# A change to a kernel

A Trainium2 kernel in raw Bass. Each change is traced through the code before it is run; then its result is given, and at the end why.

## The inputs

From the reference program:

~~~python
D_MODEL = 1024
BATCH = 1
SEQ = 256
DEPTH = 2
CHUNK = 64
EXPAND = 2
D_INNER = EXPAND * D_MODEL
POOL_WINDOWS = (2, 4, 8, 16)
N_POOL_GROUPS = len(POOL_WINDOWS)
POOL_GROUP = D_INNER // N_POOL_GROUPS
HGRN_HEAD_DIM = 128
HGRN_HEADS = D_INNER // HGRN_HEAD_DIM
N_MIXERS = 2
N_POOL_LAYERS = (DEPTH + 1) // 2
N_HGRN_LAYERS = DEPTH // 2
EPS = 1e-6
DEPTH_2 = 1
GRID_W = 64
CTX_LEN = 256
HEAD_DIM = 64
ATT_W = D_MODEL // 2
NA_HEADS = ATT_W // HEAD_DIM
NA_ROWS_MAX = 8
NA_COLS = 16
NA_QCOLS = 16
SG_W = D_MODEL // 4
SG_GROUPS = 4
SG_CHUNK = 128
CV_W = D_MODEL // 4
CV_GROUPS = 4
CV_KERNEL = 31
MIX_W = ATT_W + SG_W + CV_W
N_IN = 3 * ATT_W + 2 * SG_W + 2 * CV_W
D_FF = 256 * ((8 * D_MODEL // 3 + 255) // 256)
FFN_KERNEL = 3
NEG_INF = -1e30
_drawn_inputs = setup_inputs
def setup_inputs(seed=0):
    out = dict(first_inputs(seed))
    for name, value in second_inputs(seed + 1).items():
        if name != "x":
            out[name + "_2"] = value
    return out
def setup_inputs(seed=0):
    import zlib
    import numpy as np
    out = dict(_drawn_inputs(seed))
    spreads = {}
    factors = {'norm1_g_2': 5.311,
     'na_rpb_2': 8.0,
     'sg_norm_g_2': 8.0,
     'sg_norm_b_2': 24.314,
     'sg_b_2': 4.881,
     'cv_b_2': 64.0,
     'cv_norm_g_2': 57.764,
     'cv_norm_b_2': 180.524,
     'norm2_g_2': 3.556,
     'ffn_conv_b_2': 23.274}
    for name, (base, spread) in spreads.items():
        noise = np.random.default_rng([zlib.crc32(name.encode()), seed]).standard_normal(out[name].shape)
        drawn = base * np.exp(spread * noise) if base else spread * noise
        out[name] = __import__('jax').numpy.asarray(drawn.astype(out[name].dtype))
    for name, factor in factors.items():
        out[name] = (out[name] * factor).astype(out[name].dtype)
    return out
~~~

## The kernel

This version passes the check below. Parts that the changes do not touch are left out, as marked.

~~~python
from contextlib import ExitStack, contextmanager
import concourse.bass as bass
from concourse import mybir
P = 128
TOK = 256
D = 1024
KD = D // P
INNER = 2048
KI = INNER // P
HEADS = KI
ATT = 512
NA_HEADS = 8
DFF = 2816
KF = DFF // P
GRID = 64
TAPS = 31
SLAB = 4096
EPS = 1e-6
# ... lines 19 to 22 left out
I32 = mybir.dt.int32
# ... lines 24 to 27 left out
class Signal:
    def __init__(self, nc, stack, name):
        self.sem = stack.enter_context(nc.semaphore(name))
# ... lines 31 to 33 left out
    def on(self, instruction, k=1):
        instruction.then_inc(self.sem, k)
        self.count += k
        return (self.sem, self.offset + self.count)
# ... lines 38 to 41 left out
def _build(nc, h, out, stack):
    pe, act, dve, pool, sp = nc.tensor, nc.scalar, nc.vector, nc.gpsimd, nc.sync
    stack.enter_context(nc.allow_non_contiguous_dma(reason="short rows of parameters"))
    base = (nc.sbuf_base + 63) // 64 * 64
    top = [base]
    def at(offset, name, shape, dt=F32):
        return nc.alloc_sbuf_tensor_at(name, [P] + shape, dt, offset=offset)
# ... lines 49 to 53 left out
    def fixed(name, shape, dt=F32):
        t = at(top[0], name, shape, dt)
        top[0] += size(shape, dt)
        return t
    class Region:
        def __init__(self, nbytes):
# ... lines 60 to 62 left out
            self.next = self.start
        def restart(self, skip=0):
            self.next = self.start + skip
        def new(self, name, shape, dt=F32):
            t = at(self.next, name, shape, dt)
            self.next += size(shape, dt)
            assert self.next <= self.end, (name, self.next - self.end)
            return t
    raw = [fixed(f"raw{j}", [SLAB]) for j in range(2)]
    w_hi = [fixed(f"w_hi{j}", [SLAB], F32R) for j in range(2)]
    w_lo = [fixed(f"w_lo{j}", [SLAB], F32R) for j in range(2)]
    XT = fixed("XT", [KD, TOK])
    XH = fixed("XH", [KD, TOK], F32R)
    XL = fixed("XL", [KD, TOK], F32R)
    ident = fixed("ident", [P])
    ones = fixed("ones", [P])
    block64 = fixed("block64", [P])
    sel8 = fixed("sel8", [15])
    table = [fixed(f"table{n}", [w]) for n, w in enumerate((128, 116, 88))]
    mod = fixed("mod", [48])
    mod_ctx = fixed("mod_ctx", [16])
    silu_c = fixed("silu_c", [16])
    lb = fixed("lb", [4, KI])
    gain = fixed("gain", [4, KD])
# ... lines 87 to 92 stand in the diff
    rR = Region(nc.sbuf_usable_end - top[0])
    acc = [stack.enter_context(nc.psum_tensor(f"acc{b}", [P, 512], F32)) for b in range(4)]
    misc = [stack.enter_context(nc.psum_tensor(f"misc{b}", [P, 512], F32)) for b in range(4)]
    def sig(name):
        return Signal(nc, stack, name)
    raw_in = [sig(f"raw_in{j}") for j in range(2)]
# ... lines 99 to 102 left out
    acc_free = [sig(f"acc_free{b}") for b in range(4)]
    V, A, G, T = (sig(n) for n in ("vector_step", "scalar_step", "pool_step", "tensor_step"))
    step_of = {V: dve, A: act, G: pool, T: pe}
    chains = (V, A, G, T)
    def wait(eng, *tokens):
        for t in tokens:
            if t is not None:
                eng.wait_ge(t[0], t[1])
    def v(f, *after, **k):
        wait(dve, *after)
        return V.on(f())
    def a(f, *after):
        wait(act, *after)
        return A.on(f())
    def g(f, *after):
        wait(pool, *after)
        return G.on(f())
    def latest(chain):
        return (chain.sem, chain.offset + chain.count)
# ... lines 122 to 124 left out
        before = [c.count for c in chains]
# ... lines 126 to 135 left out
    def view(t, offset, *dims):
        whole = t[:, :] if len(t.shape) == 2 else t[:, :, :]
        return bass.AP(whole.tensor, offset, [list(whole.ap[0])] + [list(d) for d in dims])
    def load(pair, j, src, first=False):
        if not first:
            for done in (lo_done, lo_pool):
                sp.wait_ge(done.sem, 2 * pair + j + 1)
# ... lines 143 to 145 left out
        for part in parts:
            wide = part.shape[2]
            sp.dma_start(dst[:, :, c:c + wide], part).then_inc(raw_in[j].sem, 64 * wide // n)
            c += wide
    def split(pair, j, tiles_before, width=SLAB):
# ... lines 151 to 153 left out
        half, part = width // 2, width // 8 * 3
        for c in (slice(0, half), slice(half, width)):
            act.activation(w_hi[j][:, c], raw[j][:, c], ACT.Copy).then_inc(hi_done.sem, 1)
        for eng, halves_done, c, done in ((pool, 1, slice(0, part), lo_pool), (dve, 2, slice(part, width), lo_done)):
            eng.wait_ge(hi_done.sem, 4 * pair + 2 * j + halves_done)
            eng.tensor_tensor(w_lo[j][:, c], raw[j][:, c], w_hi[j][:, c].bitcast(F32),
                              ALU.subtract).then_inc(done.sem, 1)
# ... lines 161 to 163 left out
    def slab_ready(pair, j):
        for done in (lo_done, lo_pool):
            pe.wait_ge(done.sem, 2 * pair + j + 3)
    def project(q, b, w, cols, X, K):
        pe.wait_ge(acc_free[b].sem, q + 1)
# ... lines 169 to 175 left out
    def project_tokens(q, b, w, cols, width, X, K, half, at_col=0, first=True, last=True):
        if first:
            pe.wait_ge(acc_free[b].sem, q + 1)
# ... lines 179 to 189 left out
    def freed(q, b, instruction):
        instruction.then_inc(acc_free[b].sem, 1)
        return (acc_free[b].sem, q + 2)
# ... lines 193 to 218 left out
        return w_down[:, :, bass.ds(n * P, P)]
    s_x, s_par, s_ctx, s_row, s_pad, s_bias, s_scr = (sig(n) for n in (
        "x_in", "parameters_in", "context_in", "rows_in", "padded_in", "bias_in", "scratch_out"))
    s_ada = [sig(f"ada_in{n}") for n in range(2)]
    rM.restart()
    x_tok = rM.new("x_tok", [2, D])
# ... lines 225 to 236 stand in the diff
    for n, names in enumerate((
            ("norm_g", "pool_scale", "hgrn_lower_bounds", "hgrn_norm_g", "final_g", "c_2", "c_ctx_2",
             "norm1_g_2", "norm2_g_2", "final_norm_g_2"),
            ("ada_b_2", "cv_w_2", "cv_b_2", "cv_norm_g_2", "cv_norm_b_2"),
            ("ffn_conv_w_2", "ffn_conv_b_2"))):
        r = 0
        for name in names:
            src = h[name]
            s = src.shape
# ... lines 246 to 253 stand in the diff
    def param(name, i=0, n=1):
        t, r, k = place[name]
        if isinstance(i, int):
            return table[t][:, r + i:r + i + n]
        return table[t][:, bass.ds(i + r, n)]
    one = g(lambda: pool.memset(ident[:, :], 0.0))
    ident_ok = g(lambda: pool.affine_select(out=ident[:, :], in_=ident[:, :], compare_op=ALU.not_equal, fill=1.0,
                                            base=0, pattern=[[-1, P]], channel_multiplier=1), one)
    ones_ok = v(lambda: dve.memset(ones[:, :], 1.0))
    v(lambda: dve.memset(block64[:, :], 0.0))
    z = v(lambda: dve.memset(sel8[:, :], 0.0))
# ... lines 265 to 270 stand in the diff
    pool.sem_inc(lo_pool.sem, 2)
    m1 = g(lambda: pool.memset(mask_f[:, :, :], 1.0))
    for l in range(7):
        B = 1 << l
        mk = mask_f[:, l, :].rearrange("p (n b) -> p n b", b=B)
        t1 = g(lambda: pool.affine_select(out=mk, in_=mk, compare_op=ALU.is_ge, fill=0.0, base=0,
# ... lines 277 to 284 stand in the diff
            bb = band[:, n, c0:c1]
            b2 = g(lambda: pool.affine_select(out=bb, in_=bb, compare_op=ALU.is_ge, fill=0.0, base=0,
# ... lines 287 to 315 stand in the diff
            t = T.on(m)
# ... lines 317 to 324 stand in the diff
    v(lambda: dve.tensor_tensor(lb[:, 0, :], r0, lb[:, 2, :], ALU.subtract), t)
    t = v(lambda: dve.tensor_tensor(lb[:, 1, :], r1, lb[:, 2, :], ALU.subtract))
    t = a(lambda: act.activation(lb[:, 0:2, :], lb[:, 0:2, :], ACT.Exp, bias=0.0), t)
    t = v(lambda: dve.tensor_tensor(lb[:, 2, :], lb[:, 0, :], lb[:, 1, :], ALU.add), t)
    t = v(lambda: dve.reciprocal(lb[:, 2, :], lb[:, 2, :]), t)
    v(lambda: dve.tensor_tensor(lb[:, 3, :], lb[:, 0, :], lb[:, 2, :], ALU.mult), t)
    t = v(lambda: dve.tensor_tensor(lb[:, 1, :], lb[:, 1, :], lb[:, 2, :], ALU.mult), t)
    t = v(lambda: dve.tensor_tensor(lb[:, 0, :], lb[:, 3, :], lb[:, 1, :], ALU.add), t)
# ... lines 333 to 362 stand in the diff
    sg = at(rM.start + KI * TOK * 4, "sg", [4, TOK])
    rM.restart()
    MH = rM.new("MH", [KF, TOK], F32R)
    ML = rM.new("ML", [KF, TOK], F32R)
    def ada_load(chunk, n, *after):
# ... lines 368 to 370 left out
    def ada(chunk, turn, context):
        read = []
        for n in range(2):
            dve.wait_ge(s_ada[n].sem, 16 * turn + 16)
            for kk in range(4):
                k = 4 * n + kk
                for who in range(1 + context):
                    w, o = ada_raw[n][:, kk, :], ada_acc[:, who, :]
                    s = silu_c[:, 8 * who + k:8 * who + k + 1]
                    if k == 0:
                        t = v(lambda: dve.tensor_scalar(o, w, s, None, ALU.mult), latest(T))
                        summed = [t, t]
                    else:
                        t = v(lambda: dve.scalar_tensor_tensor(out=o, in0=w, scalar=s, in1=o, op0=ALU.mult,
                                                               op1=ALU.add), summed[who])
                    summed[who] = t
            read.append(t)
        return read
    def ada_sum(context, *after):
        wait(pe, *after)
        for who in range(1 + context):
            for n in range(4):
                m = pe.matmul(misc[1][:, 4 * who + n:4 * who + n + 1], ada_acc[:, who, n * P:n * P + P],
                              ones[:, 0:1], start=True, stop=True)
        return T.on(m)
    def ada_store(chunk, context, summed):
        t = summed
        tb, r, _ = place["ada_b_2"]
        for who in range(1 + context):
            dst = (mod, mod_ctx)[who]
            d, bias = dst[:, bass.ds(chunk * 4, 4)], table[tb][:, bass.ds(chunk * 4 + r, 4)]
            t = v(lambda: dve.tensor_tensor(d, misc[1][:, 4 * who:4 * who + 4], bias, ALU.add), t)
    W8 = [weights(j, 8) for j in range(2)]
    W4 = [weights(j, 4, n=512) for j in range(2)]
    W16 = [weights(j, 16) for j in range(2)]
    W22 = [weights(j, KF, n=P) for j in range(2)]
# ... lines 407 to 413 stand in the diff
        for n, src in enumerate((pool_in(grp, 0), pool_in(grp, 1), pool_grp(grp))):
            u = 3 * e + n
            load(3 * i + u // 2, u % 2, src)
        step = [(3 * i + (3 * e + n) // 2, (e + n) % 2) for n in range(3)]
        ahead = [(3 * i + (3 * e + n + 2) // 2, (e + n) % 2) for n in range(3)]
        for b in range(2):
            ada_load(grp, b, latest(V))
        slab_ready(*step[0])
        for b in range(4):
            project_tokens(q, b, W8[step[0][1]], (b // 2) * 256, 256, X, KD, b % 2)
        read = ada(grp, turn, True)
        wait(act, latest(T))
        for b in range(4):
            complete(act, q, b)
            f = (b // 2) * 256
            freed(q, b, act.activation(v_tok[:, b % 2, f:f + 256], acc[b][:, 0:256], ACT.Copy))
# ... lines 430 to 432 left out
        for b in range(4):
            project(q + 1, b, W8[step[1][1]], b * P, X, KD)
            for f in ((0, 1), (2, 3), (), ())[b]:
                wait(pe, *((acc_free[n].sem, q + 2) for n in (2 * (f // 2), 2 * (f // 2) + 1)))
                o = misc[2 + f // 2][:, (f % 2) * TOK:(f % 2) * TOK + TOK]
                pe.matmul(o, v_tok[:, 0, f * P:f * P + P], band[:, bass.ds(grp, 1), 0:TOK],
                          start=True, stop=False)
                m = pe.matmul(o[:, P:TOK], v_tok[:, 1, f * P:f * P + P], band[:, bass.ds(grp, 1), TOK:384],
                              start=False, stop=True)
                if f % 2:
                    pools.append(T.on(m))
# ... lines 444 to 464 left out
        rounded = []
        for b in range(5):
            if b < 4:
                wait(dve, (acc_free[b].sem, q + 3))
                complete(dve, q + 2, b)
                t = freed(q + 2, b, dve.scalar_tensor_tensor(
                    out=sg[:, b, :], in0=acc[b][:, 0:TOK], scalar=param("pool_scale", 4 * grp + b, 1),
                    in1=sg[:, b, :], op0=ALU.mult, op1=ALU.mult))
                rounded.append(a(lambda: act.activation(MH[:, bass.ds(4 * grp + b, 1), :], sg[:, b, :], ACT.Copy), t))
            if b > 0:
                n = bass.ds(4 * grp + b - 1, 1)
                m_ok = v(lambda: dve.tensor_tensor(ML[:, n, :], sg[:, b - 1, :], MH[:, n, :].bitcast(F32),
                                                   ALU.subtract), rounded[b - 1])
        split(*ahead[2], 4 * q + 12)
        ada_store(8 + grp, False, summed)
    with loop(2, V=66, A=12, T=8) as i:
        pool_group(i, 0)
        pool_group(i, 1)
    m_ok = latest(V)
    pair, q = 6, 12
    def out_projection(pair, q, w, gate=None, between=None, **per):
        with loop(2, **per) as i:
            for j in range(2):
# ... lines 488 to 490 left out
                for n in range(2):
                    b = 2 * j + n
                    project(q + i, b, W16[j], n * P, (MH, ML), KI)
                    complete(dve, q + i, b)
                    x = XT[:, bass.ds(4 * i + b, 1), :]
                    freed(q + i, b, dve.tensor_tensor(x, acc[b][:, 0:TOK], x, ALU.add))
# ... lines 497 to 503 stand in the diff
            ada_load(4 + n, b, latest(V))
# ... lines 505 to 519 stand in the diff
    QK = [rM.new(f"QK{j}", [2, TOK]) for j in range(2)]
    DD = [rM.new(f"DD{j}", [2, TOK]) for j in range(2)]
    AT = [rM.new(f"AT{j}", [3, P]) for j in range(2)]
    VT = rM.new("VT", [2, 2 * P])
    sigma = rM.new("sigma", [2, TOK])
    gsig = rM.new("gsig", [2, TOK])
# ... lines 526 to 536 stand in the diff
        for n in range(2):
            pe.matmul(misc[0][:, n * P:n * P + P], kk[:, n * P:n * P + P], qq[:, n * P:n * P + P],
                      start=True, stop=True)
        col = 2 * P
        for l in range(7):
            B = 1 << l
            for n in range(2):
                bank, c = divmod(col, 512)
                lhs = kk[:, n * P:n * P + P] if l == 0 else KQ[:, 2 * l, n * P:n * P + P]
                rhs = view(KQ, (2 * l + 1) * TOK + n * P + B, (2 * B, 64 // B), (1, B))
                o = misc[bank][:, c:c + 64].rearrange("p (n b) -> p n b", b=B)
                pe.matmul(o, lhs, rhs, start=True, stop=True)
                col += 64
        bank, c = divmod(col, 512)
        return T.on(pe.matmul(misc[bank][:, c:c + P], KQ[:, 14, 0:P], KQ[:, 15, P:TOK], start=True, stop=True))
    def score_copies(j):
        md = view(mask_diag, 0, (0, 2), (1, P))
        t = v(lambda: dve.copy_predicated(AT[j][:, 0:3:2, :], md, misc[0][:, 0:2 * P].rearrange("p (n t) -> p n t", n=2)))
        col = 2 * P
        for l in range(7):
            B = 1 << l
            bank, c = divmod(col, 512)
            dims = [(2 * B, 64 // B), (1, B)]
            o = view(AT[j], B, (2 * P, 2), *dims)
            m = view(mask_level, l * 64, (0, 2), (B, 64 // B), (1, B))
            d = misc[bank][:, c:c + P].rearrange("p (n m b) -> p n m b", n=2, b=B)
# ... lines 563 to 565 left out
        bank, c = divmod(col, 512)
        return v(lambda: dve.tensor_copy(AT[j][:, 1, :], misc[bank][:, c:c + P]), t)
# ... lines 568 to 572 left out
    def levels(j, ready):
        for l in range(LEVELS):
            B = 1 << l
            dims = [(2 * B, P // B), (TOK + B, 2), (1, B)]
            src, dec, o = view(QK[j], 0, *dims), view(DD[j], 0, *dims), view(KQ, l * 2 * TOK, *dims)
            made = v(lambda: dve.tensor_tensor(o, src, dec, ALU.mult), ready)
            if l < LEVELS - 1:
                other = view(DD[j], TOK + 2 * B - 1, (2 * B, P // B), (-B, 2), (0, B))
                ready = v(lambda: dve.tensor_tensor(dec, dec, other, ALU.mult))
        return made
    def head(i, j, q0, pair0):
# ... lines 584 to 593 left out
        if j == 0:
            wait(pe, *((acc_free[b].sem, q + 1) for b in (2, 3)))
# ... lines 596 to 624 left out
        for b, ready in zip((2, 3), g_ok):
            wait(dve, ready)
# ... lines 627 to 635 left out
    wait(pe, latest(V), latest(A), *((acc_free[b].sem, q + 1) for b in (2, 3)))
# ... lines 637 to 641 left out
    wait(pe, t, latest(A))
# ... lines 643 to 668 left out
    for n in range(0, HEADS, 2):
        b = (n // 2) % 2
        bank = misc[1 + b]
        wait(pe, read[b])
        for k in range(2):
            m = pe.matmul(bank[:, k * TOK:k * TOK + TOK], L8[0:8, (n + k) % 8, :],
                          R8[0:8, 0, (n // 8) * TOK:(n // 8) * TOK + TOK], start=True, stop=True)
        t = T.on(m)
        both = slice(n + 2, n + 4)
        pv = bank[:, :].rearrange("p (k t) -> p k t", k=2)
        read[b] = t = v(lambda: dve.tensor_tensor(O[:, both, :], O[:, both, :], pv, ALU.mult), t)
        t = v(lambda: dve.tensor_tensor(O[:, both, :], O[:, both, :], SG[:, n:n + 2, :], ALU.mult), t)
        t = a(lambda: act.activation(MH[:, n:n + 2, :], O[:, both, :], ACT.Copy), t)
        m_ok = v(lambda: dve.tensor_tensor(ML[:, n:n + 2, :], O[:, both, :], MH[:, n:n + 2, :].bitcast(F32),
                                           ALU.subtract), t)
    wait(pe, m_ok)
    x_ok = out_projection(pair, q, w_hgrn_out)
    pair, q = pair + 2, q + 2
    rM.restart()
    MIXH = rM.new("MIXH", [8, TOK], F32R)
    MIXL = rM.new("MIXL", [8, TOK], F32R)
    HCH = rM.new("HCH", [KD, TOK], F32R)
    HCL = rM.new("HCL", [KD, TOK], F32R)
    QT = rM.new("QT", [4, TOK])
    CP = rM.new("CP", [2, TOK + TAPS - 1])
    CA = rM.new("CA", [2, TOK])
    U = rM.new("U", [2, TOK])
    rR.restart()
    BIAS = rR.new("BIAS", [2, NA_HEADS, TOK])
    KT = rR.new("KT", [4, 2 * TOK])
    VV = rR.new("VV", [4, ATT])
    VG = rR.new("VG", [2, TOK])
    SR = rR.new("SR", [2, TOK])
    BS = rM.new("BS", [2, P])
    WS = rstd[:, :, :].rearrange("p a (b q) -> p (a b) q", b=2)
    c_tok = at(rM.start, "c_tok", [2, D])
# ... lines 705 to 711 stand in the diff
    scratch = nc.dram_tensor("rpb_padded", (NA_HEADS * 15, P), F32, kind="Internal").ap()
    def cols2(n, width=512):
        return w_in2[:, :, n:n + width]
    load(pair, 0, cols2(2048))
    load(pair, 1, cols2(1536))
    for b in range(4):
        for eng in (sp, pool, act, dve, pe):
            eng.wait_ge(acc_free[b].sem, q + 1)
    sp.dma_start(c_tok[:, :, :], h["ctx_2"][0].rearrange("(a p) n -> p a n", a=2)).then_inc(s_ctx.sem, 16)
# ... lines 721 to 724 left out
    n_rows = 0
    for k, name in enumerate(("sg_norm_g_2", "sg_norm_b_2")):
        sp.dma_start(SR[:, k, :], spread(name, 0, 256, P)).then_inc(s_row.sem, 16)
        n_rows += 16
    for n in range(4):
        sp.dma_start(BS[64 * (n % 2):64 * (n % 2) + 64, n // 2, :], spread("sg_b_2", n * P, P, 64))\
          .then_inc(s_row.sem, 16)
        n_rows += 16
    sp.dma_start(ws_in[:, :, :], h["sg_w_2"][0].rearrange("g p q -> p g q")).then_inc(s_row.sem, 16)
    n_rows += 16
    sp.dma_start(rpb[0:120, :], h["na_rpb_2"].rearrange("a h r c -> (a h r) c")).then_inc(s_pad.sem, 16)
    t = g(lambda: pool.memset(pad[:, :], 0.0))
    back = view(rpb, REL - 1, (-1, REL))
    t = g(lambda: pool.tensor_copy(pad[0:120, 48:48 + REL], bass.AP(back.tensor, REL - 1, [[back.ap[0][0], 120], [-1, REL]])),
          t, (s_pad.sem, 16))
    wait(sp, t)
    sp.dma_start(scratch, pad[0:120, :]).then_inc(s_scr.sem, 16)
    sp.wait_ge(s_scr.sem, 16)
    n_bias = 0
    for r in range(4):
        for r2 in range(4):
            dst = BIAS[64 * (r % 2):64 * (r % 2) + 64, r // 2, :, (3 - r2) * GRID:(4 - r2) * GRID]
            src = bass.AP(scratch.tensor, (r2 - r + 7) * P, [[1, 64], [15 * P, NA_HEADS], [1, GRID]])
            sp.dma_start(dst, src).then_inc(s_bias.sem, 16)
            n_bias += 16
    pool.wait_ge(s_bias.sem, n_bias)
    for a0 in range(2):
        for r in range(2):
            part = BIAS[64 * r:64 * r + 64, a0, :, :].rearrange("p h (r c) -> p (h r) c", c=GRID)
            left, right = part[:, :, 16:64], part[:, :, 0:48]
            t = g(lambda: pool.affine_select(out=left, in_=left, compare_op=ALU.is_ge, fill=-1e30, base=55,
                                             pattern=[[0, 32], [-1, 48]], channel_multiplier=-1))
            bias_ok = g(lambda: pool.affine_select(out=right, in_=right, compare_op=ALU.is_ge, fill=-1e30,
# ... lines 758 to 783 stand in the diff
    cz = v(lambda: dve.memset(CP[:, :, :], 0.0), (s_scr.sem, 16))
    for f in range(2):
        complete(act, q, 2 + f)
        t = freed(q, 2 + f, act.activation(CA[:, f, :], acc[2 + f][:, 0:TOK], ACT.Sigmoid, bias=0.0))
        wait(dve, t, cz)
        complete(dve, q, f)
        gated = freed(q, f, dve.tensor_tensor(CP[:, f, 15:15 + TOK], acc[f][:, 0:TOK], CA[:, f, :], ALU.mult))
# ... lines 791 to 796 stand in the diff
                w, x = param("cv_w_2", 2 * k + f), CP[:, f, k:k + TOK]
                if k == 0:
                    chain[f] = v(lambda: dve.tensor_scalar(CA[:, f, :], x, w, param("cv_b_2", f), ALU.mult,
                                                           ALU.add), (acc_free[f].sem, q + 1), chain[f])
# ... lines 801 to 812 stand in the diff
    for b in range(2):
        project_tokens(q, 2 + b, W8[1], 256, 256, X, KD, b)
    for b in range(2):
# ... lines 816 to 821 stand in the diff
        t = freed(q, 2 + b, act.activation(VG[:, b, :], acc[2 + b][:, 0:TOK], ACT.Gelu_apprx_tanh, bias=0.0))
        t = v(lambda: dve.bn_stats(stats[:, b, 0:6], VG[:, b, :]), t)
        t = v(lambda: dve.bn_aggr(stats[:, b, 6:8], stats[:, b, 0:6]), t)
        t = v(lambda: dve.tensor_scalar(stats[:, b, 0:1], stats[:, b, 7:8], EPS, None, ALU.add), t)
        t = a(lambda: act.activation(stats[:, b, 1:2], stats[:, b, 0:1], ACT.Sqrt, bias=0.0), t)
        t = v(lambda: dve.reciprocal(stats[:, b, 2:3], stats[:, b, 1:2]), t)
        t = v(lambda: dve.tensor_scalar(VG[:, b, :], VG[:, b, :], stats[:, b, 6:7], stats[:, b, 2:3], ALU.subtract,
                                        ALU.mult), t)
        t = v(lambda: dve.tensor_tensor(VG[:, b, :], VG[:, b, :], SR[:, 0, :], ALU.mult), t)
        vg_ok = v(lambda: dve.tensor_tensor(VG[:, b, :], VG[:, b, :], SR[:, 1, :], ALU.add), t)
# ... lines 832 to 837 stand in the diff
            k_ok = freed(q + who, b, act.activation(KT[:, b, who * TOK:who * TOK + TOK], acc[b][:, 0:TOK], ACT.Copy))
        if who == 0:
            wait(pe, vg_ok, ws_ok)
            for n in range(4):
                for half in range(2):
                    c = (n // 2) * TOK + half * P
                    m = pe.matmul(misc[0][64 * (n % 2):64 * (n % 2) + 64, c:c + P],
                                  VG[:, half, n * 64:n * 64 + 64], WS[:, n, :], start=True, stop=True)
            mixed = T.on(m)
# ... lines 847 to 850 left out
    mv = misc[0][:, :].rearrange("p (f a t) -> p f a t", f=2, a=2)
    uv = U[:, :, :].rearrange("p f (a t) -> p f a t", a=2)
    bsv = view(BS, 0, (P, 2), (0, 2), (1, P))
    t = v(lambda: dve.tensor_tensor(mv, mv, bsv, ALU.add))
    t = v(lambda: dve.tensor_tensor(uv, uv, mv, ALU.mult), t)
    t = a(lambda: act.activation(MIXH[:, 4:6, :], U[:, :, :], ACT.Copy), t)
    v(lambda: dve.tensor_tensor(MIXL[:, 4:6, :], U[:, :, :], MIXH[:, 4:6, :].bitcast(F32), ALU.subtract), t)
    slab_ready(pair + 1, 1)
    for b in range(4):
        project_tokens(q, b, W8[1], 0, 512, (X, HC)[b // 2], KD, b % 2)
        complete(act, q, b)
        v_ok = freed(q, b, act.activation(VV[:, b, :], acc[b][:, :], ACT.Copy))
# ... lines 863 to 866 left out
    for b in range(4):
        project(q, b, W8[0], b * P, X, KD)
# ... lines 869 to 874 left out
    wait(pe, chain[0], chain[1], latest(V))
# ... lines 876 to 885 left out
    for f in range(2):
        t2 = v(lambda: dve.tensor_scalar(CA[:, f, :], CA[:, f, :], param("cv_norm_g_2", f), param("cv_norm_b_2", f),
# ... lines 888 to 897 left out
    scale = 0.125
# ... lines 899 to 913 left out
        S, E = SS[half], EE[half]
# ... lines 915 to 924 left out
    def turn(n, half):
# ... lines 926 to 928 left out
        for k in range(4):
            m = pe.transpose(misc[2 + half][:, k * P:k * P + P], EE[half][:, k * P:k * P + P], ident[:, :])
        e_read[half] = t = T.on(m)
        turned[n, half] = a(lambda: act.activation(
            PT[:, :, half * P:half * P + P], misc[2 + half][:, :].rearrange("p (k t) -> p k t", k=4), ACT.Copy),
            t, pv_done)
    def values(n):
        r0, b = 64 * (n % 2), n // 2
        wait(pe, turned[n, 0], turned[n, 1])
        if n % 2 == 0:
            pe.wait_ge(acc_free[b].sem, q + 1)
        for k in range(4):
            m = pe.matmul(acc[b][r0:r0 + 64, 0:TOK], VV[:, k, n * 64:n * 64 + 64], PT[:, k, :],
                          start=k == 0, stop=k == 3)
        if n % 2 == 0:
            return T.on(m)
# ... lines 945 to 948 left out
    for n in range(NA_HEADS):
        for half in range(2):
# ... lines 951 to 953 left out
        for half in range(2):
            turn(n, half)
        pv_done = values(n)
        if n % 2:
            b = n // 2
            complete(act, q, b)
            t = a(lambda: act.activation(MIXH[:, b, :], acc[b][:, 0:TOK], ACT.Copy))
            wait(dve, t)
# ... lines 962 to 967 stand in the diff
        slab_ready(pr, j)
        for b in range(4):
# ... lines 970 to 978 stand in the diff
        else:
            split(pair + 4, 0, 4 * q + 4)
# ... lines 981 to 997 stand in the diff
        before = latest(V)
        for b in range(4):
            project(q, b, W8[j], b * P, X, KD)
        for f in range(2):
            complete(act, q, f)
            wait(act, before)
            t = freed(q, f, act.activation(GP[:, f, 1:1 + TOK], acc[f][:, 0:TOK], ACT.Copy))
            k = 2 * n + f
            w = [param("ffn_conv_w_2", KF * tap + k, 1) for tap in range(3)]
            t = v(lambda: dve.tensor_scalar(GC[:, f, :], GP[:, f, 0:TOK], w[0], param("ffn_conv_b_2", k, 1),
                                            ALU.mult, ALU.add), t)
            for tap in (1, 2):
                t = v(lambda: dve.scalar_tensor_tensor(out=GC[:, f, :], in0=GP[:, f, tap:tap + TOK], scalar=w[tap],
                                                       in1=GC[:, f, :], op0=ALU.mult, op1=ALU.add), t)
            tt = a(lambda: act.activation(GC[:, f, :], GC[:, f, :], ACT.Silu, bias=0.0), t)
            wait(dve, tt)
            complete(dve, q, 2 + f)
            t = freed(q, 2 + f, dve.tensor_tensor(GC[:, f, :], GC[:, f, :], acc[2 + f][:, 0:TOK], ALU.mult))
        both = bass.ds(2 * n, 2)
        t = a(lambda: act.activation(MH[:, both, :], GC[:, :, :], ACT.Copy), t)
        t = v(lambda: dve.tensor_tensor(ML[:, both, :], GC[:, :, :], MH[:, both, :].bitcast(F32), ALU.subtract), t)
# ... lines 1019 to 1022 left out
    with loop(5, V=14, A=6) as i:
# ... lines 1024 to 1028 left out
    wait(pe, latest(V))
    pair, q = pair + 5, q + 10
    tiles = 4 * q
    def down(i, j, ahead):
# ... lines 1033 to 1035 left out
        pe.wait_ge(acc_free[j].sem, q + i + 1)
        (wh, wl) = W22[j]
        o = acc[j][:, 0:TOK]
# ... lines 1039 to 1044 left out
        x = XT[:, bass.ds(n, 1), :]
        freed(q, j, dve.scalar_tensor_tensor(out=x, in0=acc[j][:, 0:TOK], scalar=mod[:, bass.ds(40 + n, 1)],
                                             in1=x, op0=ALU.mult, op1=ALU.add))
        if ahead:
            split(pair + i + 1, j, tiles + n + 1, KF * P)
    with loop(3) as i:
        down(i, 0, True)
# ... lines 1052 to 1070 stand in the diff
        sp.dma_start(out[0, half * P:half * P + P, :], OT[:, half, :]).then_inc(s_out.sem, 16)
    sp.wait_ge(s_out.sem, 32)
_INS = ["x", "norm_g", "pool_w_in", "pool_w_grp", "pool_scale", "pool_w_out", "hgrn_w_in",
        "hgrn_lower_bounds", "hgrn_norm_g", "hgrn_w_out", "final_g", "c_2", "ctx_2", "c_ctx_2",
        "ada_w_2", "ada_b_2", "norm1_g_2", "w_in_2", "na_rpb_2", "sg_norm_g_2", "sg_norm_b_2",
        "sg_w_2", "sg_b_2", "cv_w_2", "cv_b_2", "cv_norm_g_2", "cv_norm_b_2", "w_out_2",
        "norm2_g_2", "ffn_w_up_2", "ffn_conv_w_2", "ffn_conv_b_2", "ffn_w_down_2",
        "final_norm_g_2"]
def kernel(**inputs):
# ... lines 1080 to 1089 left out
    out = nc.dram_tensor("out_0_dram", (1, TOK, D), F32, kind="ExternalOutput").ap()
# ... lines 1091 to 1093 left out
~~~

## The check

Each version is built for the chip and then run in the instruction-level simulator with its race detector on. The run must end, and the outputs must be finite and agree with the reference within bounds. A version can fail by a data race, a semaphore race, a deadlock, NaN or inf, wrong values, a read of memory that it has not written, or a refusal by the build. The simulator fills memory that was never written with NaN and refuses most reads of bytes that still belong to an earlier tile.

## Change 1, to the kernel above

~~~diff
--- before.py
+++ after.py
@@ -87,6 +87,7 @@
     mask_diag = fixed("mask_diag", [P], U8)
     mask_level = fixed("mask_level", [7, 64], U8)
     rstd = fixed("rstd", [2, TOK])
+    eps = fixed("eps", [2])
     stats = fixed("stats", [2, 8])
     soft = fixed("soft", [2, 4])
     rM = Region(2 * KF * TOK * 4)
@@ -225,12 +226,10 @@
     par = [rM.new(f"par{n}", [P]) for n in range(3)]
     rR.restart()
     band = rR.new("band", [4, 384])
-    iota_i = rM.new("iota_i", [TOK], I32)
-    iota_f = rM.new("iota_f", [TOK])
-    inverse = rM.new("inverse", [TOK])
+    iota_i = rM.new("iota_i", [16], I32)
+    first = rM.new("first", [4, 16])
     mask_f = rM.new("mask_f", [7, 64])
     SQ = rM.new("SQ", [KD, TOK])
-    XN = rM.new("XN", [KD, TOK])
     sp.dma_start(x_tok[:, :, :], h["x"][0].rearrange("(a p) n -> p a n", a=2)).then_inc(s_x.sem, 16)
     place = {}
     n_par = 0
@@ -246,8 +245,7 @@
             flat = {1: "(r c) -> r c", 2: "a (r c) -> (a r) c", 3: "a b (r c) -> (a b r) c"}[len(s)]
             src = src.rearrange(flat, c=P)
             k = src.shape[0]
-            if n_par >= 0:
-                sp.dma_start(par[n][r:r + k, :], src).then_inc(s_par.sem, 16)
+            sp.dma_start(par[n][r:r + k, :], src).then_inc(s_par.sem, 16)
             n_par += 1
             place[name] = (n, r, k)
             r += k
@@ -265,6 +263,7 @@
     v(lambda: dve.memset(block64[0:64, 0:64], 1.0), z)
     v(lambda: dve.memset(block64[64:P, 64:P], 1.0))
     sel_ok = v(lambda: dve.memset(sel8[:, 7:8], 1.0))
+    eps_ok = v(lambda: dve.memset(eps[:, :], EPS))
     for b in range(4):
         dve.sem_inc(acc_free[b].sem, 1)
     dve.sem_inc(lo_done.sem, 2)
@@ -277,8 +276,9 @@
                                           pattern=[[-2 * B, 64 // B], [0, B]], channel_multiplier=1), m1)
         mask_ok = g(lambda: pool.affine_select(out=mk, in_=mk, compare_op=ALU.is_ge, fill=0.0, base=B - 1,
                                                pattern=[[2 * B, 64 // B], [0, B]], channel_multiplier=-1), t1)
-    i1 = g(lambda: pool.iota(iota_i[:, :], pattern=[[1, TOK]], base=1, channel_multiplier=0))
-    b1 = g(lambda: pool.memset(band[:, :, :], 1.0))
+    i1 = g(lambda: pool.iota(iota_i[:, :], pattern=[[1, 16]], base=1, channel_multiplier=0))
+    for n in range(4):
+        b1 = g(lambda: pool.memset(band[:, n, :], 1.0 / (2 << n)))
     for n in range(4):
         w = 2 << n
         for half, (c0, c1) in enumerate(((0, 256), (256, 384))):
@@ -287,29 +287,38 @@
                                               pattern=[[1, c1 - c0]], channel_multiplier=-1), b1)
             b3 = g(lambda: pool.affine_select(out=bb, in_=bb, compare_op=ALU.is_ge, fill=0.0, base=w - 1,
                                               pattern=[[-1, c1 - c0]], channel_multiplier=1), b2)
-    f1 = v(lambda: dve.tensor_copy(iota_f[:, :], iota_i[:, :]), i1, b3, mask_ok)
-    v(lambda: dve.tensor_copy(mask_level[:, :, :], mask_f[:, :, :]))
-    mask2_ok = v(lambda: dve.tensor_copy(mask_diag[:, :], ident[:, :]), ident_ok)
-    for n in range(4):
-        w = 2 << n
-        f2 = v(lambda: dve.tensor_scalar(inverse[:, :], iota_f[:, :], float(w), None, ALU.min), f1)
-        f3 = v(lambda: dve.reciprocal(inverse[:, :], inverse[:, :]), f2)
-        v(lambda: dve.tensor_tensor(band[:, n, 0:256], band[:, n, 0:256], inverse[:, :], ALU.mult), f3)
-        f1 = v(lambda: dve.tensor_tensor(band[:, n, 256:384], band[:, n, 256:384], inverse[:, P:TOK], ALU.mult))
-        for c in (0, 256):
-            f1 = v(lambda: dve.tensor_tensor(band[:, n, c:c + P], band[:, n, c:c + P], ident[:, :], ALU.subtract), f1)
-    band_ok = f1
-    pe.wait_ge(s_par.sem, 16 * n_par)
-    wait(pe, ident_ok)
-    for n, wdt in enumerate((128, 116, 88)):
-        m = pe.transpose(misc[3][:, n * P:n * P + wdt], par[n][0:wdt, :], ident[0:wdt, 0:wdt])
-    par_t = T.on(m)
-    for n, wdt in enumerate((128, 116, 88)):
-        par_ok = v(lambda: dve.tensor_copy(table[n][:, :], misc[3][:, n * P:n * P + wdt]), par_t)
+    def roots(X, sq, ready, bank, *free):
+        for k in range(KD):
+            t = a(lambda: act.activation(sq[:, k, :], X[:, k, :], ACT.Square, bias=0.0), ready[k])
+            wait(pe, t, *(free if k == 0 else ()))
+            m = pe.matmul(misc[bank][:, 0:TOK], ones[:, :], sq[:, k, :], start=k == 0, stop=k == KD - 1)
+        t = T.on(m)
+        a(lambda: act.activation(eps[:, 1:2], eps[:, 0:1], ACT.Sqrt, bias=0.0), eps_ok)
+        t = a(lambda: act.activation(rstd[:, 1, :], misc[bank][:, 0:TOK], ACT.Sqrt, bias=eps[:, 0:1], scale=1.0 / D), t)
+        return v(lambda: dve.reciprocal(rstd[:, 0, :], rstd[:, 1, :]), t)
+    def normed(X, xn, gain_of, ready):
+        return [v(lambda: dve.scalar_tensor_tensor(out=xn[:, k, :], in0=X[:, k, :], scalar=gain_of(k),
+                                                   in1=rstd[:, 0, :], op0=ALU.mult, op1=ALU.mult), ready)
+                for k in range(KD)]
+    def norm_in(X, xn, hi, lo, gain_of, shift_of, ready):
+        rounded, done = [], []
+        for k in range(KD + 2):
+            if k < KD:
+                t = v(lambda: dve.scalar_tensor_tensor(out=xn[:, k, :], in0=X[:, k, :], scalar=gain_of(k),
+                                                       in1=rstd[:, 0, :], op0=ALU.mult, op1=ALU.mult), ready)
+                shift = shift_of(k) if shift_of else 0.0
+                rounded.append(a(lambda: act.activation(hi[:, k, :], xn[:, k, :], ACT.Identity, bias=shift), t))
+            if k > 1:
+                n = k - 2
+                shift = shift_of(n) if shift_of else 0.0
+                done.append(v(lambda: dve.scalar_tensor_tensor(out=lo[:, n, :], in0=xn[:, n, :], scalar=shift,
+                                                               in1=hi[:, n, :].bitcast(F32), op0=ALU.add,
+                                                               op1=ALU.subtract), rounded[n]))
+        return done
     def turn_in(src, dst, arrived, frees):
         wait(pe, arrived, *frees)
         done = []
-        for n, (half, kq) in enumerate(((0, 0), (0, 4), (1, 0), (1, 4))):
+        for n, (half, kq) in enumerate(((0, 0), (1, 0), (0, 4), (1, 4))):
             for k in range(4):
                 m = pe.transpose(misc[n][:, k * P:k * P + P],
                                  src[:, half, (kq + k) * P:(kq + k + 1) * P], ident[:, :])
@@ -317,8 +326,28 @@
             done.append(v(lambda: dve.tensor_copy(
                 dst[:, kq:kq + 4, half * P:half * P + P],
                 misc[n][:, :].rearrange("p (k t) -> p k t", k=4)), t))
-        return done[-1]
-    x_ok = turn_in(x_tok, XT, (s_x.sem, 16), (par_ok,))
+        return [done[1 + 2 * (k // 4)] for k in range(KD)]
+    x_ok = turn_in(x_tok, XT, (s_x.sem, 16), (ident_ok,))
+    t = roots(XT, SQ, x_ok, 0, x_ok[-1])
+    pe.wait_ge(s_par.sem, 16 * n_par)
+    for n, wdt in enumerate((128, 116, 88)):
+        m = pe.transpose(misc[3][:, n * P:n * P + wdt], par[n][0:wdt, :], ident[0:wdt, 0:wdt])
+    par_t = T.on(m)
+    for n, wdt in enumerate((128, 116, 88)):
+        par_ok = v(lambda: dve.tensor_copy(table[n][:, :], misc[3][:, n * P:n * P + wdt]), par_t)
+    wait(dve, par_ok)
+    wait(act, par_ok)
+    xn_ok = norm_in(XT, SQ, XH, XL, lambda k: param("norm_g", k), None, t)
+    for n in range(4):
+        f1 = v(lambda: dve.tensor_scalar(first[:, n, :], iota_i[:, :], float(2 << n), 0.5 ** (n + 1), ALU.min, ALU.mult),
+               i1)
+    f1 = v(lambda: dve.reciprocal(first[:, :, :], first[:, :, :]), f1)
+    f1 = v(lambda: dve.tensor_tensor(band[:, :, 0:16], band[:, :, 0:16], first[:, :, :], ALU.mult), f1, b3)
+    for c in (0, TOK):
+        band_ok = v(lambda: dve.tensor_tensor(band[:, :, c:c + P], band[:, :, c:c + P],
+                                              view(ident, 0, (0, 4), (1, P)), ALU.subtract), f1, ident_ok)
+    v(lambda: dve.tensor_copy(mask_level[:, :, :], mask_f[:, :, :]), mask_ok)
+    mask2_ok = v(lambda: dve.tensor_copy(mask_diag[:, :], ident[:, :]))
     r0 = param("hgrn_lower_bounds", 0, KI)
     r1 = param("hgrn_lower_bounds", KI, KI)
     t = v(lambda: dve.tensor_tensor(lb[:, 2, :], r0, r1, ALU.max), par_ok)
@@ -333,30 +362,9 @@
     t = v(lambda: dve.tensor_tensor(lb[:, 0, :], lb[:, 0, :], lb[:, 3, :], ALU.subtract), t)
     lb_ok = v(lambda: dve.tensor_scalar(lb[:, 1, :], lb[:, 0, :], -1.0, 1.0, ALU.mult, ALU.add), t)
     silu_ok = a(lambda: act.activation(silu_c[:, :], param("c_2", 0, 16), ACT.Silu, bias=0.0), par_ok)
-    def rms(X, sq, xn, ready, bank, free):
-        t = a(lambda: act.activation(sq[:, :, :], X[:, :, :], ACT.Square, bias=0.0), ready)
-        wait(pe, t, free, ones_ok)
-        for k in range(KD):
-            m = pe.matmul(misc[bank][:, 0:TOK], ones[:, :], sq[:, k, :], start=k == 0, stop=k == KD - 1)
-        t = T.on(m)
-        t = v(lambda: dve.tensor_scalar(rstd[:, 0, :], misc[bank][:, 0:TOK], 1.0 / D, EPS, ALU.mult, ALU.add), t)
-        t = a(lambda: act.activation(rstd[:, 1, :], rstd[:, 0, :], ACT.Sqrt, bias=0.0), t)
-        t = v(lambda: dve.reciprocal(rstd[:, 0, :], rstd[:, 1, :]), t)
-        r = view(rstd, 0, (0, KD), (1, TOK))
-        return v(lambda: dve.tensor_tensor(xn[:, :, :], X[:, :, :], r, ALU.mult), t)
-    def halves(src, hi, lo, k, ready, scale=None, shift=None):
-        if scale is not None:
-            if shift is None:
-                ready = v(lambda: dve.tensor_scalar(src[:, k, :], src[:, k, :], scale, None, ALU.mult), ready)
-            else:
-                ready = v(lambda: dve.tensor_scalar(src[:, k, :], src[:, k, :], scale, shift, ALU.mult, ALU.add), ready)
-        t = a(lambda: act.activation(hi[:, k, :], src[:, k, :], ACT.Copy), ready)
-        return v(lambda: dve.tensor_tensor(lo[:, k, :], src[:, k, :], hi[:, k, :].bitcast(F32), ALU.subtract), t)
-    t = rms(XT, SQ, XN, x_ok, 0, x_ok)
-    for k in range(KD):
-        xn_ok = halves(XN, XH, XL, k, t, param("norm_g", k))
     ada_raw = [rR.new(f"ada_raw{n}", [4, 512]) for n in range(2)]
     ada_acc = rR.new("ada_acc", [2, 512])
+    p_hi_at = rR.next
     p_hi = rR.new("p_hi", [4, TOK], F32R)
     p_lo = rR.new("p_lo", [4, TOK], F32R)
     v_tok = at(rM.start + (KF + KI) * TOK * 4, "v_tok", [2, 512])
@@ -407,7 +415,7 @@
     X = (XH, XL)
     split(0, 0, None)
     split(0, 1, None)
-    wait(pe, xn_ok, band_ok)
+    wait(pe, xn_ok[-1], band_ok)
     wait(dve, silu_ok)
     def pool_group(i, e):
         grp, q, turn = 2 * i + e, 6 * i + 3 * e, 4 * i + 2 * e
@@ -497,7 +505,7 @@
                 if finish:
                     finish()
                 split(pair + i + 1, j, 4 * (q + i) + 2 * j + 2)
-        return (acc_free[3].sem, q + 3)
+        return [(acc_free[k % 4].sem, q + 2 + k // 4) for k in range(KD)]
     wait(pe, m_ok)
     def late_ada(n):
         for b in range(2):
@@ -505,15 +513,10 @@
         read = ada(4 + n, 8 + n, False)
         return lambda: ada_store(4 + n, False, ada_sum(False, read[1]))
     x_ok = out_projection(pair, q, w_pool_out, between=late_ada, V=18, T=2)
-    for b in range(3):
-        wait(act, (acc_free[b].sem, q + 3))
     pair, q = pair + 2, q + 2
-    rM.restart()
-    SQ2 = rM.new("SQ2", [KD, TOK])
-    XN2 = rM.new("XN2", [KD, TOK])
-    t = rms(XT, SQ2, XN2, x_ok, 0, latest(V))
-    for k in range(KD):
-        xn_ok = halves(XN2, XH, XL, k, t, param("norm_g", KD + k))
+    SQ2 = at(p_hi_at, "SQ2", [KD, TOK])
+    t = roots(XT, SQ2, x_ok, 0, latest(V))
+    xn_ok = norm_in(XT, SQ2, XH, XL, lambda k: param("norm_g", KD + k), None, t)[-1]
     wait(pe, xn_ok)
     rM.restart()
     KQ = rM.new("KQ", [LEVELS * 2, TOK])
@@ -526,11 +529,11 @@
     rR.restart()
     O = rR.new("O", [HEADS + 2, TOK])
     SG = rR.new("SG", [HEADS, TOK])
-    zs = xn_ok
+    zs = x_ok[-1]
     for t0 in (KQ, *QK, *AT, VT):
         zs = g(lambda: pool.memset(t0[:, :, :], 0.0), zs)
     wait(pe, zs)
-    wait(act, zs, x_ok)
+    wait(act, zs)
     wait(dve, zs)
     def score_matmuls(j):
         kk, qq = QK[j][:, 0, :], QK[j][:, 1, :]
@@ -705,7 +708,6 @@
     XC = at(rM.start + 8192, "XC", [KD, TOK])
     ws_in = at(rM.start + 32768, "ws_in", [4, P])
     SQ3 = at(rR.start + 16384, "SQ3", [KD, TOK])
-    XN3 = at(rR.start + 24576, "XN3", [KD, TOK])
     pad = at(rM.start + 36864, "pad", [P])
     REL = 31
     rpb = at(rM.start + 36864 + 512, "rpb", [REL])
@@ -758,26 +760,21 @@
                                                    base=-56, pattern=[[0, 32], [1, 48]],
                                                    channel_multiplier=1), t)
     wait(pool, bias_ok)
-    t = rms(XT, SQ3, XN3, x_ok, 0, latest(V))
-    for k in range(KD):
-        x_ok = v(lambda: dve.tensor_scalar(XT[:, k, :], XN3[:, k, :], param("final_g", k), None, ALU.mult), t)
     for n, (gname, m0, s0) in enumerate((("norm1_g_2", mod, 8), ("norm1_g_2", mod_ctx, 8), ("norm2_g_2", mod, 32))):
         gain_ok = v(lambda: dve.scalar_tensor_tensor(out=gain[:, n, :], in0=m0[:, s0:s0 + 8], scalar=1.0,
                                                      in1=param(gname, 0, 8), op0=ALU.add, op1=ALU.mult))
-    t = rms(XT, SQ3, XN3, x_ok, 0, gain_ok)
-    for k in range(KD):
-        xn_ok = halves(XN3, XH, XL, k, t, gain[:, 0, k:k + 1], mod[:, k:k + 1])
-    xc_ok = turn_in(c_tok, XC, (s_ctx.sem, 16), (xn_ok,))
-    t = rms(XC, SQ3, XN3, xc_ok, 0, xc_ok)
-    for k in range(KD):
-        hc_ok = halves(XN3, HCH, HCL, k, t, gain[:, 1, k:k + 1], mod_ctx[:, k:k + 1])
+    t = roots(XT, SQ3, x_ok, 0, latest(V))
+    x_ok = normed(XT, XT, lambda k: param("final_g", k), t)
+    t = roots(XT, SQ3, x_ok, 0, x_ok[0])
+    wait(dve, gain_ok)
+    xn_ok = norm_in(XT, SQ3, XH, XL, lambda k: gain[:, 0, k:k + 1], lambda k: mod[:, k:k + 1], t)
     HC = (HCH, HCL)
     for n, (c, j) in enumerate(((512, 0), (1024, 1), (0, 0))):
         load(pair + 1 + n // 2, j, cols2(c))
     load(pair + 2, 1, w_out2[:, :, 0:512])
     load(pair + 3, 0, w_out2[:, :, 512:1024])
     load(pair + 3, 1, up_slab(0))
-    wait(pe, xn_ok, hc_ok)
+    wait(pe, xn_ok[-1])
     slab_ready(pair, 0)
     for b in range(4):
         project(q, b, W8[0], b * P, X, KD)
@@ -791,6 +788,7 @@
     split(pair + 1, 0, 4 * q + 4)
     q += 1
     chain = [gated, gated]
+    xc_ok = turn_in(c_tok, XC, (s_ctx.sem, 16), ())
     def conv(k0, k1):
         for k in range(k0, k1):
             for f in range(2):
@@ -801,12 +799,9 @@
                 else:
                     chain[f] = v(lambda: dve.scalar_tensor_tensor(out=CA[:, f, :], in0=x, scalar=w, in1=CA[:, f, :],
                                                                   op0=ALU.mult, op1=ALU.add), chain[f])
-    pe.wait_ge(s_row.sem, n_rows)
-    dve.wait_ge(s_row.sem, n_rows)
-    for n in range(4):
-        m = pe.transpose(misc[3][:, n * P:n * P + P], ws_in[:, n, :], ident[:, :])
-    t = T.on(m)
-    ws_ok = v(lambda: dve.tensor_copy(WS, misc[3][:, :].rearrange("p (g q) -> p g q", g=4)), t)
+    def context():
+        t = roots(XC, SQ3, xc_ok, 0, xc_ok[-1])
+        return norm_in(XC, SQ3, HCH, HCL, lambda k: gain[:, 1, k:k + 1], lambda k: mod_ctx[:, k:k + 1], t)[-1]
     slab_ready(pair, 1)
     for b in range(2):
         project(q, b, W8[1], b * P, X, KD)
@@ -816,6 +811,14 @@
         complete(act, q, b)
         u_ok = freed(q, b, act.activation(U[:, b, :], acc[b][:, 0:TOK], ACT.Gelu_apprx_tanh, bias=0.0))
     split(pair + 1, 1, 4 * q + 4)
+    hc_ok = context()
+    pe.wait_ge(s_row.sem, n_rows)
+    dve.wait_ge(s_row.sem, n_rows)
+    wait(pe, hc_ok)
+    for n in range(4):
+        m = pe.transpose(misc[3][:, n * P:n * P + P], ws_in[:, n, :], ident[:, :])
+    t = T.on(m)
+    ws_ok = v(lambda: dve.tensor_copy(WS, misc[3][:, :].rearrange("p (g q) -> p g q", g=4)), t)
     conv(0, 8)
     for b in range(2):
         complete(act, q, 2 + b)
@@ -832,6 +835,8 @@
     q += 1
     slab_ready(pair + 1, 0)
     for who, xx in enumerate((X, HC)):
+        if who:
+            wait(pe, hc_ok)
         for b in range(4):
             project(q + who, b, W8[0], b * P, xx, KD)
             complete(act, q + who, b)
@@ -962,6 +967,7 @@
             mix_ok = freed(q, b, dve.tensor_tensor(MIXL[:, b, :], acc[b][:, 0:TOK],
                                                    MIXH[:, b, :].bitcast(F32), ALU.subtract))
     q += 1
+    x_ok = []
     wait(pe, mix_ok)
     for n in range(2):
         pr, j = pair + 2 + (n + 1) // 2, (n + 1) % 2
@@ -970,9 +976,9 @@
             project(q, b, W8[j], b * P, (MIXH, MIXL), KD)
             complete(dve, q, b)
             k = 4 * n + b
-            x_ok = freed(q, b, dve.scalar_tensor_tensor(out=XT[:, k, :], in0=acc[b][:, 0:TOK],
+            x_ok.append(freed(q, b, dve.scalar_tensor_tensor(out=XT[:, k, :], in0=acc[b][:, 0:TOK],
                                                         scalar=mod[:, 16 + k:17 + k], in1=XT[:, k, :],
-                                                        op0=ALU.mult, op1=ALU.add))
+                                                        op0=ALU.mult, op1=ALU.add)))
         if n == 0:
             split(pair + 3, 1, 4 * q + 4)
             load(pair + 4, 0, up_slab(1))
@@ -981,17 +987,15 @@
             load(pair + 4, 1, up_slab(2))
         q += 1
     SQ4 = at(rR.start, "SQ4", [KD, TOK])
-    XN4 = at(rR.start + 8192, "XN4", [KD, TOK])
     GP = at(rR.start + 16384, "GP", [2, TOK + 2])
     GC = at(rR.start + 20480, "GC", [2, TOK])
     rM.restart()
     MH = rM.new("MH_c", [KF, TOK], F32R)
     ML = rM.new("ML_c", [KF, TOK], F32R)
     gz = v(lambda: dve.memset(GP[:, :, :], 0.0))
-    t = rms(XT, SQ4, XN4, x_ok, 0, latest(V))
-    for k in range(KD):
-        xn_ok = halves(XN4, XH, XL, k, t, gain[:, 2, k:k + 1], mod[:, 24 + k:25 + k])
-    wait(pe, xn_ok)
+    t = roots(XT, SQ4, x_ok, 0, latest(V))
+    xn_ok = norm_in(XT, SQ4, XH, XL, lambda k: gain[:, 2, k:k + 1], lambda k: mod[:, 24 + k:25 + k], t)
+    wait(pe, xn_ok[-1])
     wait(act, gz)
     def up(pr, j, n, q, after=None):
         slab_ready(pr, j)
@@ -1052,19 +1056,17 @@
         down(i, 1, True)
     down(3, 0, False)
     down(3, 1, False)
-    x_ok = (acc_free[1].sem, q + 5)
-    wait(act, (acc_free[0].sem, q + 5))
+    x_ok = [(acc_free[k % 2].sem, q + 2 + k // 2) for k in range(KD)]
     OT = at(rR.start + 24576, "OT", [2, D])
-    t = rms(XT, SQ4, XN4, x_ok, 0, latest(V))
-    for k in range(KD):
-        t2 = v(lambda: dve.tensor_scalar(XN4[:, k, :], XN4[:, k, :], param("final_norm_g_2", k), None, ALU.mult), t)
-    wait(pe, t2)
+    t = roots(XT, SQ4, x_ok, 0, latest(V))
+    xn_ok = normed(XT, SQ4, lambda k: param("final_norm_g_2", k), t)
     s_out = sig("out_stored")
+    wait(pe, xn_ok[-1])
     for half in range(2):
         for kq in range(2):
             n = 2 * half + kq
             for k in range(4):
-                m = pe.transpose(misc[n][:, k * P:k * P + P], XN4[:, 4 * kq + k, half * P:half * P + P], ident[:, :])
+                m = pe.transpose(misc[n][:, k * P:k * P + P], SQ4[:, 4 * kq + k, half * P:half * P + P], ident[:, :])
             t = T.on(m)
             t = v(lambda: dve.tensor_copy(OT[:, half, kq * 512:kq * 512 + 512], misc[n][:, :]), t)
         wait(sp, t)
~~~

### Trace

1. The diff, hunk by hunk:
- New fixed tile `eps` [2].
- rM setup: `iota_i` shrinks to 16, `first` [4,16] is new, `iota_f`, `inverse` and `XN` go.
- An always-true guard on the parameter DMA goes.
- `eps_ok` memset on Vector.
- `band` is pre-filled with 1/w by Pool.
- `roots`, `normed` and `norm_in` replace `rms` and `halves`. `turn_in` is reordered and returns a list. The parameter transposes (misc[3]) move behind the first `roots` (misc[0]).
- `p_hi_at`, and `wait(pe, xn_ok[-1], band_ok)`.
- `out_projection` returns eight tokens. `SQ2` moves from rM to rR over `p_hi`/`p_lo`, and `zs` starts from `x_ok[-1]`.
- Block 2: `XN3` goes, gains are computed first, `XT` is normalised in place, and the context turn-in, its norm and the `WS` transposes move later.
- Attention output, FFN and final norm use token lists; `XN4` goes.

2. `eps`. It grows the fixed area by 8 bytes before rounding, so no space sum is called for. The memset fills both columns. The first reader, `act.activation(eps[:, 1:2], eps[:, 0:1], ACT.Sqrt...)`, waits `eps_ok`. The following Sqrt reads column 0 as a [P,1] bias while only column 1 was rewritten. The activation computes sqrt(sum/D + 1e-6), as before. A later reciprocal waits an A token counted after the column 1 write, and the squares of the next `roots` wait Vector tokens later than that reciprocal, so repeated writes are ordered.

3. Band values. For n=0, w=2: `first` = min(i,2)*0.5, so i=1 gives 0.5 and i≥2 gives 1; the reciprocals are 2 and 1. Times band 0.5 this is 1, then 0.5, which is 1/min(t+1,2). For n=3, w=16: i=1 gives 1/16, reciprocal 16, band 1; i=16 gives 1/16. Beyond column 15 the minimum is always w, so 16 columns suffice. Columns 256:384 are outputs 128..255, all 1/w. Identity is subtracted at 0 and 256, as before. `iota_i` is int32 read directly; the Trainium skill says integer operands are converted to fp32, exact below 2^24. Pool's last `b3` is waited by the multiply, and both subtractions come later on Vector and wait `f1, ident_ok`. `band_ok` names the second, so its count covers both.

4. Initial turn-in. Order is (0,0),(1,0),(0,4),(1,4); `done[1 + 2 * (k // 4)]` is done[1] for k=0..3 and done[3] for k=4..7, each after both token halves. In `roots` ACT squares tile k after `ready[k]`. Was `ones_ok` lost? PE waits `x_ok[-1]`, a Vector count later than the ones memset, which closes it. The same wait shows misc[0] and misc[3] are drained before the sum and the parameter transposes reuse them. `wait(dve, par_ok)` covers the table read by the same engine, needed because the skill's "VectorE: DVE Perf Modes" says a same-engine read after write is unsafe without a semaphore.

5. `norm_in`, with xn = SQ. Vector overwrites SQ[k] after `ready`, the reciprocal, which follows ACT's Sqrt, which follows PE's last matmul; PE is done with SQ. ACT makes hi = xn + shift after that write's token. At trip k=2, lo[0] waits `rounded[0]`, which also implies xn[0] landed; trips 8 and 9 finish lo[6] and lo[7]. lo = (xn + shift) - hi is the old residue. All operands are SBUF, scalars are immediates or [P,1].

6. rM in the first layer: x_tok 0..8192, par to 9728, iota to about 9792, first to 10048, mask_f to 11840, SQ to 20032 (sizes before any rounding). `sg` is at 16384 and overlaps SQ. Could `sg` be written early? PE waits `xn_ok[-1]` before any pool projection, and group results depend on PE. `mask_level` is copied from mask_f after `band_ok`, while MH group 2 (8192..12288) overwrites mask_f; that ACT write waits a Vector token `t` of the group, much later than the copy. Closed. `v_tok` at 38912 touches none of it.

7. `out_projection` tokens. In trip i bank b is freed from q+i+1 to q+i+2 for tile 4i+b; the list gives `acc_free[k % 4]`, `q + 2 + k // 4`: with q=12, tile 0 waits 14, tile 5 waits 15 on bank 1, tile 7 waits 15 on bank 3. Matches.

8. `SQ2` at `p_hi_at` is 8192 bytes, exactly p_hi plus p_lo (4096 each). Its first write waits tile 0's update, which waited PE's out projection, which follows the last p_hi reads in PE order; the skill's TensorE page says matmuls complete in order. ada_raw and ada_acc lie below it. SG later covers 18432..34816 of rR and so overlaps SQ2 at 26624..34816; `wait(pe, xn_ok)` stands before the head projections, so anything derived from them follows the last SQ2 read.

9. `zs = x_ok[-1]`: do Pool memsets of KQ, QK, AT and VT race the norm? They lie in rM, while SQ2, XH, XL and XT do not. MH and ML were last read by PE for tile 7, whose completion that token implies; `sg` and `v_tok` are older. The removed ACT waits on `acc_free` are replaced by the eight waits in `roots`.

10. Block 2, XT. Gains read `mod` written in the pool phase; Vector has since waited on PE and ACT work ordered behind those stores. `normed(XT, XT, ...)` is elementwise in place and follows the squares through `t`. The second `roots` waits `x_ok[k]` per tile, and PE waits `x_ok[0]`, later than ACT's read of misc[0]. Vector waits `gain_ok` before reading gain.

11. Context turn-in with frees `()`. PE has already waited `xn_ok[-1]`, which covers ACT's reads of misc[0] and misc[3] and older Vector reads of misc[1] and misc[2]. XC is rM 8192..16384, the MIXL bytes; MIXL is first written after `mixed`, and PE waited `hc_ok` before that. c_tok (MIXH bytes) is read by PE earlier still. CP and CA sit above 36864.

12. `context()` uses SQ3 at rR 16384..24576, the same bytes as KT. Could ACT write KT while Vector reads SQ3? `wait(pe, hc_ok)` before the weight transposes precedes every K projection, so KT follows. `WS` aliases `rstd`: the copy waits transposes issued after `hc_ok`, so every rstd use of the norm is finished, and misc[3] was released by `xc_ok[-1]`. ws_in is covered by the `s_row` wait, before QT is written. Banks acc[2], acc[3] hold results meanwhile, and `context` needs neither, so no cycle of waits arises.

13. Attention output: appended tokens are in order k=4n+b. SQ4 (rR 0..8192) replaces BIAS bytes, whose readers precede `mix_ok`, which PE waited. `rstd` held WS earlier: ACT's Sqrt waits a PE token behind the WS matmuls. The final list gives k=7 as acc_free[1], q+5, and k=6 as acc_free[0], q+5, the old values; k=0 gives q+2. The index inside `down` is left out, but the even/odd banks and old end values agree. The output transposes read SQ4 after `xn_ok[-1]`; OT at 24576 is apart.

14. Weighing: no fault was found. The riskiest new access is the late context norm through SQ3 and rstd, closed by `wait(pe, hc_ok)` ahead of the `ws_in` transposes; next is SQ2 over p_hi/p_lo, closed by `ready[k]` with the `out_projection` tokens. What remains is code left out that might use a removed name or tight space. The forecast is a pass.

Verdict before the run: it passes the check (chance of passing: 87 in 100).

### Result

The version passed the check.

## Why change 1 passed

A near version failed with a data race:

~~~text
RaceCondition: Single-core race (core 0)
WRITE(SQ2_2563) without proper synchronization with prior op READ(ada_raw1_359) which is DVE instruction #255, but this WRITE is only synchronized with DVE instructions through #248.
[cut]
~~~

From that version to this one:

~~~diff
--- before.py
+++ after.py
@@ -365,4 +365,5 @@
     ada_raw = [rR.new(f"ada_raw{n}", [4, 512]) for n in range(2)]
     ada_acc = rR.new("ada_acc", [2, 512])
+    p_hi_at = rR.next
     p_hi = rR.new("p_hi", [4, TOK], F32R)
     p_lo = rR.new("p_lo", [4, TOK], F32R)
@@ -514,5 +515,5 @@
     x_ok = out_projection(pair, q, w_pool_out, between=late_ada, V=18, T=2)
     pair, q = pair + 2, q + 2
-    SQ2 = at(rR.start + 16384, "SQ2", [KD, TOK])
+    SQ2 = at(p_hi_at, "SQ2", [KD, TOK])
     t = roots(XT, SQ2, x_ok, 0, latest(V))
     xn_ok = norm_in(XT, SQ2, XH, XL, lambda k: param("norm_g", KD + k), None, t)[-1]
@@ -802,10 +803,4 @@
         t = roots(XC, SQ3, xc_ok, 0, xc_ok[-1])
         return norm_in(XC, SQ3, HCH, HCL, lambda k: gain[:, 1, k:k + 1], lambda k: mod_ctx[:, k:k + 1], t)[-1]
-    pe.wait_ge(s_row.sem, n_rows)
-    dve.wait_ge(s_row.sem, n_rows)
-    for n in range(4):
-        m = pe.transpose(misc[3][:, n * P:n * P + P], ws_in[:, n, :], ident[:, :])
-    t = T.on(m)
-    ws_ok = v(lambda: dve.tensor_copy(WS, misc[3][:, :].rearrange("p (g q) -> p g q", g=4)), t)
     slab_ready(pair, 1)
     for b in range(2):
@@ -818,4 +813,11 @@
     split(pair + 1, 1, 4 * q + 4)
     hc_ok = context()
+    pe.wait_ge(s_row.sem, n_rows)
+    dve.wait_ge(s_row.sem, n_rows)
+    wait(pe, hc_ok)
+    for n in range(4):
+        m = pe.transpose(misc[3][:, n * P:n * P + P], ws_in[:, n, :], ident[:, :])
+    t = T.on(m)
+    ws_ok = v(lambda: dve.tensor_copy(WS, misc[3][:, :].rearrange("p (g q) -> p g q", g=4)), t)
     conv(0, 8)
     for b in range(2):
~~~

The easiest place to break was the new home of `SQ2`. In `rR`, `band` takes 6144 bytes, `ada_raw` runs to 22528, `ada_acc` to 26624, and `p_hi` with `p_lo` to 34816. `SQ2` at `p_hi_at` fills 26624..34816 exactly, so it touches no ada buffer.

The near version put it at `rR.start + 16384`, bytes 16384..24576, over `ada_raw1` and `ada_acc`. `roots` starts the ACT square of tile k after `ready[k]` alone, an `acc_free` token of one tile. `late_ada` still has Vector reads of `ada_raw[1]` after an early tile's update. The message shows this: the write is ordered with DVE through #248, the read is #255. Which square wrote is not named; likely an early one.

At `p_hi_at` the same early token is enough. It follows a Vector update that waited PE's output projection, and PE's last reads of the rounded pool tiles come before that.

The near version also filled `WS`, an alias of `rstd`, before `context()` rewrites `rstd`. This version puts `wait(pe, hc_ok)` and the transposes after it. That fault's effect is not run.

The rule, from the message and the code: with no barrier between, a write over reused bytes that another engine has read or written needs a token later than every such access.

On a chip. No chip run of this version is shown, and a pass in the simulator leaves that open.

The trace in hindsight. The forecast was right. Step 8 decided it: `SQ2` covers exactly `p_hi` plus `p_lo`, 8192 bytes from 26624, with `ada_raw` and `ada_acc` below, and its first write follows PE's last reads of them. Step 12 closed the other place, `WS` over `rstd`, with `wait(pe, hc_ok)`. The pass settles the doubt left in step 14 over removed names and space. Step 13 rested on left-out lines of `down`, and step 8 on left-out uses of `p_hi`.

To carry over. When one wait for all tiles becomes per-tile waits, check that the first tile's token still follows every old reader of the bytes the scratch tile reuses, side computations on other engines included. Check aliases such as `WS` over `rstd` when a norm moves later.
